# A change to a kernel

A Trainium2 kernel in Tile. Each change is traced through the code before it is run; then its result is given, and at the end why.

## The inputs

From the reference program:

~~~python
D_MODEL = 1024
BATCH = 1
SEQ = 2048
DEPTH = 1
DEC_BATCH = 8
DEC_SEQ = 16
PAST_LEN = 128
CHUNK = 64
GDN_HEADS = 4
GDN_HEAD_DIM = 128
GDN_WIDTH = GDN_HEADS * GDN_HEAD_DIM
SC_WIDTH = D_MODEL - GDN_WIDTH
GDN_CONV = 4
SC_CONV = 3
D_FF = -(-8 * D_MODEL // (3 * 256)) * 256
EPS = 1e-6
OFF_QKV = 3 * GDN_WIDTH
OFF_Z = OFF_QKV + GDN_WIDTH
OFF_B = OFF_Z + GDN_HEADS
OFF_A = OFF_B + GDN_HEADS
OFF_SB = OFF_A + SC_WIDTH
OFF_SC = OFF_SB + SC_WIDTH
IN_DIM = OFF_SC + SC_WIDTH
kernel_name = 'hybrid_gdn_shortconv_stream_step'
_drawn_inputs = setup_inputs
def setup_inputs(seed: int = 0) -> dict:
    key = jax.random.key(seed)
    ks = jax.random.split(key, 24)
    f32 = jnp.float32
    def nrm(k, shape, scale):
        return jax.random.normal(k, shape, f32) * scale
    def gain(k, shape):
        return 1.0 + 0.02 * jax.random.normal(k, shape, f32)
    dt = jnp.exp(jax.random.uniform(ks[9], (DEPTH, GDN_HEADS), f32, np.log(1e-3), np.log(1e-1)))
    return {
        'x_prompt': nrm(ks[0], (BATCH, SEQ, D_MODEL), 1.0),
        'x_sample': nrm(ks[1], (DEC_BATCH, DEC_SEQ, D_MODEL), 1.0),
        'cache_gdn_conv': nrm(ks[2], (DEPTH, DEC_BATCH, GDN_CONV - 1, 3 * GDN_WIDTH), 1.0),
        'state_gdn': nrm(ks[3], (DEPTH, DEC_BATCH, GDN_HEADS, GDN_HEAD_DIM, GDN_HEAD_DIM), 0.05),
        'cache_sc_conv': nrm(ks[4], (DEPTH, DEC_BATCH, SC_CONV - 1, SC_WIDTH), 1.0),
        'norm_mix_pre': gain(ks[5], (DEPTH, D_MODEL)),
        'w_in': nrm(ks[6], (DEPTH, D_MODEL, IN_DIM), D_MODEL ** -0.5),
        'conv_qkv_w': nrm(ks[7], (DEPTH, GDN_CONV, 3 * GDN_WIDTH), GDN_CONV ** -0.5),
        'a_log': jnp.log(jax.random.uniform(ks[8], (DEPTH, GDN_HEADS), f32, 1.0, 16.0)),
        'dt_bias': dt + jnp.log(-jnp.expm1(-dt)),
        'gdn_norm_w': gain(ks[10], (DEPTH, GDN_HEAD_DIM)),
        'conv_sc_w': nrm(ks[11], (DEPTH, SC_CONV, SC_WIDTH), SC_CONV ** -0.5),
        'w_o': nrm(ks[12], (DEPTH, D_MODEL, D_MODEL), D_MODEL ** -0.5),
        'norm_mix_post': gain(ks[13], (DEPTH, D_MODEL)),
        'norm_ffn_pre': gain(ks[14], (DEPTH, D_MODEL)),
        'w_gate': nrm(ks[15], (DEPTH, D_MODEL, D_FF), D_MODEL ** -0.5),
        'w_up': nrm(ks[16], (DEPTH, D_MODEL, D_FF), D_MODEL ** -0.5),
        'w_down': nrm(ks[17], (DEPTH, D_FF, D_MODEL), D_FF ** -0.5),
        'norm_ffn_post': gain(ks[18], (DEPTH, D_MODEL)),
    }
def setup_inputs(seed=0):
    import zlib
    import numpy as np
    out = dict(_drawn_inputs(seed))
    spreads = {}
    factors = {'gdn_norm_w': 5.744, 'norm_mix_post': 3.327, 'norm_ffn_pre': 3.429, 'norm_ffn_post': 5.037}
    for name, (base, spread) in spreads.items():
        noise = np.random.default_rng([zlib.crc32(name.encode()), seed]).standard_normal(out[name].shape)
        drawn = base * np.exp(spread * noise) if base else spread * noise
        out[name] = __import__('jax').numpy.asarray(drawn.astype(out[name].dtype))
    for name, factor in factors.items():
        out[name] = (out[name] * factor).astype(out[name].dtype)
    return out
~~~

## The kernel

This version passes the check below. Parts that the changes do not touch are left out, as marked.

~~~python
from contextlib import ExitStack
import numpy as np
import concourse.bass as bass
import concourse.tile as tile
from concourse import mybir
from concourse._compat import with_exitstack
F32 = mybir.dt.float32
F32R = mybir.dt.float32r
BF16 = mybir.dt.bfloat16
AF = mybir.ActivationFunctionType
ALU = mybir.AluOpType
PSUM = bass.MemoryType.PSUM
DRAM = bass.MemoryType.DRAM
P = 128
D = 1024
KD = D // P
# ... lines 17 to 19 left out
NT = 17
SAMPLE = 16
NS = 8
LS = 16
EPS = 1e-6
NEG = -1.0e30
GROUPS = [[0, 1, 2, 3], [4, 5, 6, 7], [8, 9, 10], [11, 12, 16], [13, 14, 15]]
PLACE = {t: (gi, i) for gi, g in enumerate(GROUPS) for i, t in enumerate(g)}
MAXT = max(len(g) for g in GROUPS)
W1 = MAXT * P
WF = max(W1, 2 * P + NS * (LS + 3))
# ... lines 31 to 36 left out
PLAN = {0: (13, 19, 21, 25, 31, 34, 38, 51, (66, 68, 70), 75),
# ... lines 38 to 43 left out
         {"k": (14, 14, 17, 17), "q": (28, 28, 31, 31), "v": (46, 46, 52, 52)})
TLS = True
O_SPLIT = 7
NPD, NPT, NPG = 3, 2, 2
NR, NKV, NACC = 3, 2, 3
# ... lines 49 to 56 stand in the diff
NDQ = 12
NDW = 21
FGROUPS = [list(range(0, 6)), list(range(6, 12)), list(range(12, 17))]
FPLACE = {t: (gi, i) for gi, g in enumerate(FGROUPS) for i, t in enumerate(g)}
FCHUNKS = [range(0, 4), range(4, 8), range(8, 12), range(12, 16), range(16, 22)]
FCH = {f: (ch, kk) for ch, c in enumerate(FCHUNKS) for kk, f in enumerate(c)}
# ... lines 63 to 81 left out
def kernel_body(
    ctx: ExitStack,
# ... lines 84 to 88 left out
    w_o,
# ... lines 90 to 104 left out
):
    nc = tc.nc
    V, A, G, T = nc.vector, nc.scalar, nc.gpsimd, nc.tensor
    const = ctx.enter_context(tc.tile_pool(name="const", bufs=1))
    dram = ctx.enter_context(tc.tile_pool(name="dram", bufs=1, space=DRAM))
    mixo = [dram.tile([P, H, P], F32, name=f"mixo{t}") for t in range(NT)]
    mixs = [dram.tile([P, 4, len(g) * P], F32, name=f"mixs{gi}") for gi, g in enumerate(GROUPS)]
    wsplit = [dram.tile([P, 2, KD, P], F32, name=f"wsplit{j}") for j in range(28)]
    hTd = [dram.tile([P, KD, len(g) * P], F32, name=f"hTd{gi}") for gi, g in enumerate(FGROUPS)]
# ... lines 114 to 119 stand in the diff
    half_eye = consts[:, 904:]
    ident, ones = cst[:, 0:128], cst[:, 128:256]
    vec = const.tile([P, 147], F32, name="vec")
    nc.scalar.dma_start(out=vec, in_=vecs)
# ... lines 124 to 129 left out
    def rstd(small, ss, n, scale, eps, tag):
        m = small.tile([P, n], F32, tag=tag[0] + "m", name=tag + "m")
        V.tensor_scalar(out=m, in0=ss, scalar1=scale, scalar2=eps, op0=ALU.mult, op1=ALU.add)
        r = small.tile([P, n], F32, tag=tag + "r", name=tag + "r")
        G.tensor_tensor(out=r, in0=m, in1=neghalf[:, :n], op=ALU.pow)
        return r
    def mm3(ps, pairs):
        n = len(pairs)
        for i, (l, r) in enumerate(pairs):
            T.matmul(ps, l, r, start=(i == 0), stop=(i == n - 1))
    ps_o, ps_a = ExitStack(), ExitStack()
    ps_p = ctx.enter_context(ExitStack())
    with ExitStack() as ph:
# ... lines 143 to 145 left out
        wk = ph.enter_context(tc.tile_pool(name="wk", bufs=1))
        small = ph.enter_context(tc.tile_pool(name="small", bufs=2))
# ... lines 148 to 155 left out
        masks = gp.tile([P, 648], F32, name="masks")
        tri_p, tri_s, blk_s, smask, neg_p, neg_s = (masks[:, a - 256:b - 256] for a, b in list(CONSTS.values())[2:])
        half = gp.tile([P, 4 * MAXT], F32, name="half")
        V.memset(half, 0.5)
# ... lines 160 to 166 stand in the diff
        hp = inner.enter_context(tc.tile_pool(name="hp", bufs=KD + NHX))
        wp = inner.enter_context(tc.tile_pool(name="wp", bufs=2))
        cp = inner.enter_context(tc.tile_pool(name="cp", bufs=2))
        h4 = lambda a: a.rearrange("p (h d) -> p h d", h=H)
# ... lines 171 to 176 left out
        G.memset(ones_r.bitcast(F32), 1.0)
        def diagonal(r, n):
# ... lines 179 to 183 left out
            for v in (rh.bitcast(F32), rl):
# ... lines 185 to 187 left out
                both.append(rg)
            return both
        def spread(both, n):
            c = n * P
            ps = tbank()
            for q, rg in enumerate(both):
                T.matmul(ps[:, :c], ones_r, rg[:, :c], start=not q, stop=bool(q))
            rb = small.tile([P, W1], F32, tag="rb", name="rb")
            A.copy(rb[:, :c], ps[:, :c])
            return rb
        def split(xk, k, c, hi, lo):
            h = hp.tile([P, W1], F32R, tag="hi", name="hi")
            l = hp.tile([P, W1], F32R, tag="lo", name="lo")
            mark["hi"] = A.activation(h[:, :c], xk[:, :c], AF.Copy, scale=g_pre[:, k:k + 1])
            V.scalar_tensor_tensor(l[:, :c], xk[:, :c], g_pre[:, k:k + 1],
                                   h[:, :c].bitcast(F32), op0=ALU.mult, op1=ALU.subtract)
            hi.append(h)
            lo.append(l)
        def x_rows_load(tiles, i, nx):
            if not i:
                nx["ss"] = small.tile([P, 2 * MAXT], F32, tag="xss", name="xss")
                nx["hi"], nx["lo"], nx["xk"] = [], [], []
            nx["xt"] = []
            for q in range(2):
                xt = cp.tile([P, W1], F32, tag="x", name="xt")
# ... lines 213 to 215 left out
        def x_rows(i, nx):
            for q, xt in enumerate(nx["xt"]):
                acc = nx["ss"][:, q * MAXT + i:q * MAXT + i + 1]
                with tc.issue_after(mark["A"].ins):
                    A.activation(xt, xt, AF.Square, accum_out=acc)
        def x_factors(tiles, nx):
            n = len(tiles)
            ss = nx["ss"]
# ... lines 224 to 240 left out
        wloads = []
        stores = []
        def weights(j, gi):
# ... lines 244 to 251 left out
            wr = wp.tile([P, KD, P], F32, tag="wr", name="wr", bufs=2)
            parts = 1 if wloads else 2
# ... lines 254 to 285 left out
        def flush(ins=None):
# ... lines 287 to 291 left out
        def conv_qkv(tiles, ci, ps, dst, rb):
# ... lines 293 to 296 left out
            acc = cp.tile([P, WF], F32, tag="acc", name="acc", bufs=NACC)
# ... lines 298 to 313 left out
            mark["V"] = taps(acc[:, :f], lambda d: R[:, d:d + f], w, 4)
# ... lines 315 to 331 left out
        def sm(nm, w=4 * MAXT):
            return small.tile([P, w], F32, tag=nm, name=nm)
        def finish_block(j, ps, g):
# ... lines 335 to 378 left out
            if kind == "H":
                cs = g["cs"]
                g["acc"] = acc = cp.tile([P, WF], F32, tag="acc", name="acc", bufs=NACC)
# ... lines 382 to 393 left out
                mark["V"] = taps(acc[:, :f], lambda d: u[:, d:d + f], w, 3)
            if kind == "B":
                acc = g["acc"]
                last = h == 3 and g["gi"] + 1 == len(GROUPS)
                yo = wk.tile([P, NS * P], F32, tag="st", name="yo", bufs=NST)[:, :W1] if last else cp.tile([P, W1], F32, tag="cs", name="yo")
# ... lines 399 to 497 left out
            grow = dram.tile([4 * MAXT, P], F32, name=f"grow{g['gi']}")
# ... lines 499 to 538 left out
        def solve_load(g):
            n = g["n"]
            As, Ts = (wk.tile([P, 1024], F32, tag=nm, name=nm) for nm in ("As", "Ts"))
            Ts = Ts[:, :512]
# ... lines 543 to 552 left out
            As = As[:, :1024].rearrange("p (j i) -> p j i", j=32)
            V.transpose(As.rearrange("p j i -> p i j"), pk.unsqueeze(2).broadcast_to([P, 32, 2, 4 * MAXT]))
            g.update(As=As, Ts=Ts.rearrange("p (i c) -> p i c", i=32))
        def solve(g, js):
            As, Ts = g["As"], g["Ts"]
# ... lines 558 to 565 left out
            utd = wk.tile([P, 1024], F32, tag="As", name="utd")
# ... lines 567 to 570 left out
        def level_a(g):
            n, npr, ud, td = g["n"], g["npr"], g["ud"], g["td"]
            ps = bank()
            for i in range(npr):
                for h in range(H):
                    q = (4 * i + h) * 32
                    for b in (0, 64):
                        r1, r2 = slice(b, b + 32), slice(b + 32, b + 64)
                        T.matmul(ps[r2, q:q + 32], AU[r1, i, h, r2], td[r1, i, h, :], start=True, stop=True)
            xs = wk.tile([P, 1024], F32, tag="Ts", name="xs")[:, :1024].rearrange("p (t h c) -> p t h c", t=MAXT, h=H)
# ... lines 581 to 588 left out
                    (V.tensor_copy if g["gi"] else A.copy)(U[r, :n, :, r], ud[r, :n])
            g["xs"] = xs
        def level_b(g):
            npr, ud, xs = g["npr"], g["ud"], g["xs"]
            ps = bank()
            for i in range(npr):
                for h in range(H):
                    q = (4 * i + h) * 32
                    for b in (0, 64):
                        r1, r2 = slice(b, b + 32), slice(b + 32, b + 64)
# ... lines 599 to 601 left out
            for b in (0, 64):
                r1, r2 = slice(b, b + 32), slice(b + 32, b + 64)
# ... lines 604 to 725 left out
            kz, qz = (wk.tile([P, 1024], F32, tag=tg, name=nm)[:, :32 * NS] for tg, nm in (("As", "kz"), ("Ts", "qz")))
# ... lines 727 to 735 left out
        def sample_head(g, i, h):
            c = slice(i * P, (i + 1) * P)
            st = wk.tile([P, NS, P], F32, tag="st", name="st", bufs=NST)
# ... lines 739 to 783 left out
        def plan(g, nx, events):
            gi, n, npr = g["gi"], g["n"], g["npr"]
            def at(t, f, *a):
                events.setdefault(t, []).append(lambda: f(*a))
# ... lines 788 to 790 left out
            rates, sums, decay, mask, norms, pairs, load, store, levels, chunks = PLAN[gi]
# ... lines 792 to 801 left out
            for b in range(4):
                at(load + 2 + 3 * b * (store - load - 2) // 13, solve, g, range(8 * b, min(31, 8 * b + 8)))
            at(store, solve_store, g)
            a, b, d = levels
            at(a, level_a, g)
            at(b, level_b, g)
            for step, t in enumerate((d, d + 2, d + 4)):
                at(t, level_cd, g, step)
            t = chunks
            if npr < n:
                at(t, sample_start, g, npr)
# ... lines 813 to 815 left out
                at(u + 10, lambda: out_norm(g, npr, smp["o"]))
                at(u + 17, lambda: out_turn(g, npr, smp["o"]))
# ... lines 818 to 820 left out
            if nx is not None:
                tiles = GROUPS[gi + 1]
                m = len(tiles)
                for i in range(m):
                    at(43 + 4 * i, x_rows_load, tiles, i, nx)
                    at(46 + 4 * i, x_rows, i, nx)
                b = 47 + 4 * m + (0 if gi else 3)
                at(b - 3, x_factors, tiles, nx)
                at(b, x_spread, tiles, nx)
                ts = [62, 65, 68, 69, 70, 71, 72, 73]
                for k in range(KD):
                    at(ts[k], x_load, tiles, k, nx)
                    if k < NHX:
                        at(max(ts[k], b) + 5, x_norm, tiles, k, nx)
                        at(max(ts[k], b) + 6, x_split, tiles, k, nx)
                    else:
                        at(max(ts[k], b) + 6, x_norm, tiles, k, nx)
            else:
# ... lines 839 to 844 stand in the diff
            early_m[:] = [vt, sz]
            gi, i = PLACE[0]
            with tc.issue_after(wloads[-1].ins):
                if q < 4:
                    c = slice(512 * (q % 2), 512 * (q % 2) + 512)
# ... lines 850 to 855 stand in the diff
            for k in range(NHX, KD):
                x_split(tiles, k, nx)
        region = ph.enter_context(ExitStack())
        region.enter_context(tc.manual_schedule(engines={mybir.EngineType.PE}))
# ... lines 860 to 865 left out
        G.memset(idle.bitcast(F32), 0.0)
# ... lines 867 to 869 left out
        for k in range(KD):
            raw = (U if k < 4 else AU)[:, k % 4].rearrange("p h c -> p (h c)")[:, :c]
            nc.sync.dma_start(out=raw, in_=xs0[k])
            raws.append(raw)
            if not k:
                fetch()
            split(raw, k, c, hi, lo)
        fetch()
        wba_after = mark["rest"]
        for k, raw in enumerate(raws):
            if k % 2:
                sq = cp.tile([P, W1], F32, tag="cs" if k < 4 else "vraw", name="sq", bufs=2 if k < 4 else NKV)
            else:
                sq = xbuf()
                sqs.append(sq)
            with tc.issue_after(mark["cast"].ins), tc.issue_after(mark["rest"].ins):
# ... lines 886 to 929 left out
        rg = diagonal(rx, n)
# ... lines 931 to 933 left out
        rb2 = wk.tile([P, NS, P], F32, tag="st", name="rb2", bufs=NST).rearrange("p s v -> p (s v)")[:, :W1]
# ... lines 935 to 943 left out
        for gi, tiles in enumerate(GROUPS):
# ... lines 945 to 990 left out
        pft = ps_p.enter_context(tc.tile_pool(name="pft", bufs=3, space=PSUM, reuse_waits="tile"))
        gpost = op.tile([P, D], F32, name="gpost")
        ojunk = op.tile([P, 512], BF16, name="ojunk")
        spare = [op.tile([P, D], F32, tag="hx", name="hx"), op.tile([P, KD, P], F32, tag="ht", name="ht"),
                 oa.tile([P, KD, P], F32, tag="mr", name="mr")]
        wo = {k: [oa.tile([P, D], F32R, name=f"{nm}{k}") for nm in ("woh", "wol")] for k in reversed(range(KD))}
        woh, wol = ([wo[k][q] for k in range(KD)] for q in range(2))
        ready_m = []
        def mix_split(v):
            mh = oa.tile([P, KD // 2, P], F32R, tag="mh", name="mh", bufs=3)
            ml = oa.tile([P, KD // 2, P], F32R, tag="ml", name="ml", bufs=3)
            A.copy(mh, v)
            V.tensor_sub(ml, v, mh.bitcast(F32))
            return mh, ml
        for k in range(KD):
            wh, wl = wo[k]
            if k < len(early_w):
                for q, v in enumerate(early_w[k]):
                    a, b = (h4(w[:, 512 * q:512 * q + 512]) for w in (wh, wl))
# ... lines 1010 to 1017 stand in the diff
                ready_m.append(mix_split(early_m[k]))
        for a, b in last_stores:
            nc.sync.dma_start(out=a, in_=b)
        nc.sync.dma_start(out=gpost, in_=rows_[0].partition_broadcast(P))
        def o_load(t):
            mr = None
            if t:
                m = oa.tile([P, KD, P], F32, tag="mr", name="mr") if t > 1 else spare[2]
# ... lines 1026 to 1029 left out
            xt = op.tile([P, D], F32, tag="xo", name="xo", bufs=2)
            nc.sync.dma_start(out=xt, in_=x[t])
            return mr, xt
        rows_in, omark = {0: o_load(0)}, {}
        def o_tile(t):
            mr, xt = rows_in.pop(t)
# ... lines 1036 to 1039 left out
            for kh in range(2):
                mh, ml = halves_m[kh]
                for j in range(4):
                    k = 4 * kh + j
                    for ci, (m_, w_) in enumerate(((mh, woh), (mh, wol), (ml, woh))):
                        for n in range(2):
                            T.matmul(pss[n], m_[:, j, :], w_[k][:, n * 512:(n + 1) * 512],
                                     start=(k == 0 and ci == 0), stop=(k == KD - 1 and ci == 2))
            ss = op.tile([P, 4], F32, tag="oss", name="oss", bufs=2)
            for n in range(2):
                A.activation(ojunk, pss[n], AF.Square, accum_out=ss[:, n:n + 1])
            V.tensor_add(ss[:, 0:1], ss[:, 0:1], ss[:, 1:2])
            r = rstd(op, ss[:, 0:1], 1, 1.0 / D, EPS, "ox")
# ... lines 1053 to 1055 left out
                omark["V"] = V.tensor_add(xt[:, c], xt[:, c], pss[n])
# ... lines 1057 to 1087 left out
    SUMS = ("sA", "sB", "sC", "sD")
    SUMF = range(12, 20, 2)
    def down_chunk(ch):
        c = len(FCHUNKS[ch]) // 2
        def load(q):
            r = []
            for f in (FCHUNKS[ch][2 * q], FCHUNKS[ch][2 * q + 1]):
                t = dr.tile([P, D], F32, tag="dr", name="dr", bufs=4)
                with tc.issue_after(wl[0].ins) if not dring else ExitStack():
                    nc.sync.dma_start(out=t, in_=w_dn[f])
                r += [t[:, :512], t[:, 512:]]
            return r
# ... lines 1100 to 1142 left out
    KH = KD // 2
    PARTS = ("B11", "T3", "T1", "T2", "B21", "T4", "B22")
    HW = max(len(g) for g in FGROUPS) * P // 2
    with ExitStack() as ph:
        ks = ctx.enter_context(tc.tile_pool(name="ks", bufs=1, reuse_waits="tile"))
# ... lines 1148 to 1157 left out
        def ffn_sums(gi, hs, fs, sums=None, ks=range(KH)):
            hw = len(FGROUPS[gi]) * P // 2
            t3, t2 = sums or ([], [])
            for k in ks:
                b11, b12, b21, b22 = blocks(gi, hs, k)
                t3.append(fs.tile([P, HW], F32, tag="t3", name="ft3", bufs=KH)[:, :hw])
                V.tensor_sub(t3[k], b22, b12)
                V.tensor_sub(b12, b12, b11)
                t2.append(fs.tile([P, HW], F32, tag="t2", name="ft2", bufs=KH)[:, :hw])
                V.tensor_sub(t2[k], b22, b12)
            return t3, t2
        def ffn_prep(gi, hs, sums=None, fs=None):
# ... lines 1170 to 1172 left out
            for nm in PARTS:
                for k in range(KH):
                    b11, b12, b21, b22 = blocks(gi, hs, k)
                    if nm == "T3" and not sums:
                        t3.append(ks.tile([P, 512], F32R, tag=SUMS[k], name="ft3").bitcast(F32)[:, :hw])
# ... lines 1178 to 1192 left out
        with tc.tile_pool(name="fs", bufs=1, reuse_waits="tile") as fs:
# ... lines 1194 to 1203 left out
        fe = ph.enter_context(tc.tile_pool(name="fe", bufs=1, reuse_waits="tile"))
# ... lines 1205 to 1209 left out
        def gu_weights(gi, f):
            pool = fb if (gi * NF + f) % 2 else fe
            rg = pool.tile([P, D], F32, tag="rg", name="rg")
            ru = pool.tile([P, D], F32, tag="ru", name="ru")
            a11, a12, a21, a22 = rg[:, :512], rg[:, 512:], ru[:, :512], ru[:, 512:]
            e0 = V if gi else G
            if gi and f < NSP:
                a11 = a12 = a22 = None
# ... lines 1218 to 1240 left out
        forder = [(gi, f) for gi in range(len(FGROUPS)) for f in range(NF)]
        fpend = []
        def ffetch(n=7):
            if n == 7 and not forder:
                return
            if not fpend or len(fpend[-1][2]) == 7:
                gi, f = forder.pop(0)
                fpend.append((gi, f, [], gu_weights(gi, f)))
            for _ in range(n):
                fpend[-1][2].append(next(fpend[-1][3]))
        def product(ps, w, b, first):
            wh, wl = w
            bh, bl = b
            hw = ps.shape[-1]
            for k in range(KH):
                c = slice(k * P, (k + 1) * P)
                for ci, (w_, b_) in enumerate(((wh, bh), (wh, bl), (wl, bh))):
                    T.matmul(ps, w_[:, c], b_[k][:, :hw], start=(first and k == 0 and ci == 0),
                             stop=(k == KH - 1 and ci == 2), skip_group_check=not first)
        def gu_start(gi, f, X):
            hw = len(FGROUPS[gi]) * P // 2
# ... lines 1262 to 1264 left out
            for b, w, nm in zip(banks, W, ("B11", "T3", "T1", "T2")):
                product(b, w, X[nm], True)
            return banks
        for t in range(O_SPLIT + len(PARTS), NT):
            if t == NT - 1:
                ffetch(NWE)
            o_tile(t)
        ps_a.close()
# ... lines 1273 to 1278 stand in the diff
            g_, f_, W, _ = fpend.pop(0)
            def ct(nm):
                return fb.tile([P, HW], F32, tag=nm, name=nm)[:, :hw]
            w = dict(zip(("A12", "A22", "S4"), W[4:]))
            b1, b3, b4, b2 = banks
            s1, s7, s5 = ct("m1"), ct("m7"), ct("m5")
            A.copy(s1, b1)
            A.copy(s7, b3)
            ins = A.copy(s5, b4)
            with tc.issue_after(ins.ins):
                while fstores and (f + 1 < NF or gi + 1 == len(FGROUPS)):
                    nc.scalar.dma_start(**fstores.pop(0))
            product(b1, w["A12"], X["B21"], False)
            product(b3, w["A22"], X["T4"], False)
            product(b4, w["S4"], X["B22"], False)
            ffetch()
            u2 = ct("u2")
            V.tensor_add(u2, s1, b2)
            (V if gi else G).tensor_tensor(out=s7, in0=s7, in1=s5, op=ALU.add)
# ... lines 1298 to 1301 left out
            (V if gi else G).tensor_tensor(out=s7, in0=s7, in1=u2, op=ALU.add)
            V.tensor_add(c12, u2, b4)
            gmark["A"] = A.activation(c12, c12, AF.Silu)
            ch, kk = FCH[f]
            q, c = kk // 2, len(FCHUNKS[ch]) // 2
            if kk % 2 == 0:
                a11 = fb.tile([P, HW], F32, tag="a11", name="a11", bufs=2)
                a21 = fb.tile([P, HW], F32, tag="a21", name="a21", bufs=2)
                held[gi] = a11, a21
                v1, v2 = a11[:, :hw], a21[:, :hw]
            else:
                a11, a21 = held[gi]
                pt = fb.tile([P, 6, HW], F32, tag="pt", name="pt")
                v1, v2 = pt[:, 3, :hw], pt[:, 4, :hw]
            V.tensor_mul(v1, c21, sg0)
            gmark["V"] = V.tensor_mul(v2, s7, c12)
# ... lines 1318 to 1323 stand in the diff
                with tc.issue_after(gmark["V"].ins) if f + 1 == NF and gi + 1 < len(FGROUPS) else ExitStack():
                    V.tensor_sub(pt[:, 1, :hw], a11, a21)
                V.tensor_sub(pt[:, 2, :hw], pt[:, 0, :hw], a11)
# ... lines 1327 to 1339 stand in the diff
            for f in range(NF):
                gate_up(gi, f, hid, gu_start(gi, f, hid))
                if (gi, f) == (0, 0):
                    omark["last"]()
                    ps_o.close()
                    fd = side.enter_context(tc.tile_pool(name="fd", bufs=1, reuse_waits="tile", side="right"))
                if f == 3 and gi + 1 < len(FGROUPS):
                    hload, hs = ffn_load(gi + 1, fd), []
                if gi + 1 < len(FGROUPS):
                    if 4 <= f < 4 + KD:
                        with tc.issue_after(wl[0].ins):
                            hs.append(next(hload))
                    if f in SUMF:
                        with tc.issue_after(gmark["V"].ins):
                            t3 = ffn_sums(gi + 1, hs, fd, t3 if f > SUMF[0] else None, [SUMF.index(f)])
                elif f == 2:
                    side.close()
                    dr = late.enter_context(tc.tile_pool(name="dr", bufs=1, reuse_waits="tile", side="right"))
                    c = len(FCHUNKS[0]) // 2
                    a = dr.tile([P, 2, c * P], F32, tag="ar0", name="ar0")
                    with tc.issue_after(wl[0].ins):
                        nc.sync.dma_start(out=a, in_=partd[0][0][0, :, 0:2].rearrange("p i q c -> p i (q c)"))
                    first_parts = [dr.tile([P, 2, c * P], F32R, name=f"as0{i}") for i in range(3)]
                elif f == 4:
                    with tc.issue_after(gmark["A"].ins), tc.issue_after(gmark["V"].ins):
                        for i, b in enumerate(first_parts[:2]):
                            A.copy(b[:, 0], a[:, i])
                            V.tensor_sub(b[:, 1], a[:, i], b[:, 0].bitcast(F32))
                    a = dr.tile([P, 2, c * P], F32, tag="ar0", name="ar0")
                    with tc.issue_after(wl[0].ins):
# ... lines 1370 to 1372 left out
                elif f == 7:
                    with tc.issue_after(gmark["A"].ins), tc.issue_after(gmark["V"].ins):
                        b = first_parts[2]
                        A.copy(b[:, 0], a[:, 0])
                        V.tensor_sub(b[:, 1], a[:, 0], b[:, 0].bitcast(F32))
                    prep_step(1)
                elif 10 <= f < 12 + NDR:
                    with tc.issue_after(gmark["A"].ins), tc.issue_after(gmark["V"].ins):
                        prep_step(1)
    with ExitStack() as ph:
        da = ph.enter_context(tc.tile_pool(name="da", bufs=1, reuse_waits="tile"))
        dn = ph.enter_context(tc.tile_pool(name="dn", bufs=1, reuse_waits="tile"))
        MC = max(len(c) for c in FCHUNKS)
        def acc_add(dst, ps, eng=V):
            return eng.tensor_tensor(out=dst, in0=dst, in1=ps, op=ALU.add)
        def rows(u):
            gi, j = u
            g, hw = FGROUPS[gi][0] * P, len(FGROUPS[gi]) * P // 2
            n = P if j < len(FGROUPS[gi]) // 2 else 64
            return [(g + j * P, n), (g + hw + j * P, n)]
        yr = y.rearrange("t p d -> (t p) d")
        def load_x2(xt, p0, r0, n):
            while n:
                t, o = divmod(r0, P)
# ... lines 1397 to 1409 stand in the diff
            a = da.tile([P, 4 * MC * P // 2], F32, tag="ar", name="ar", bufs=3)
            a = a[:, :(hi - lo) * n].rearrange("p (i c) -> p i c", c=n)
            (nc.gpsimd if front else nc.sync).dma_start(out=a, in_=src[:, lo:hi].rearrange("p i q c -> p i (q c)"))
            return [a[:, i] for i in range(hi - lo)]
        def product(ps, ch, a, i, start):
            c = len(FCHUNKS[ch]) // 2
            while (ch, i, c - 1) not in dring:
                prep_step(1)
# ... lines 1418 to 1432 stand in the diff
            for p0, (r0, n) in places:
                load_x2(xt, p0, r0, n)
            ss = dn.tile([P, 2], F32, tag="ss2", name="fss2", bufs=3)
            r = dn.tile([P, 1], F32, tag="fr", name="fr", bufs=3)
# ... lines 1437 to 1448 stand in the diff
                c = slice(512 * h, 512 * h + 512)
# ... lines 1450 to 1462 stand in the diff
            gi, j = u
            c = len(FCHUNKS[ch]) // 2
            end = ch == len(FCHUNKS) - 1
            src = partd[gi][ch][j]
            duo = pairs.index(u) < 2
            final = end and last
            ready = first_parts[:2] if (ch, u) == (0, pairs[0]) else first_parts[2:] if (ch, u) == (0, pairs[1]) else []
            if duo:
                parts = ready + load_parts(src, len(ready), 7 if len(ready) == 2 else 4, not ch)
                yield
            else:
                parts = load_parts(src, 0, 2) + load_parts(src, 2, 4)
            if u == pairs[1] and not ch or u != pairs[1] and ch or not duo:
                parts += load_parts(src, 4, 7)
            if u not in acc:
                acc[u] = dn.tile([P, 4, 512], F32, name=f"acc{gi}_{j}")
            a1, a3, a2, a4 = (acc[u][:, i] for i in range(4))
            b1, b2, b3, b4 = (fbank() for _ in range(4))
# ... lines 1481 to 1494 stand in the diff
                    else:
                        evac(dst, b, ch)
                elif i < 4:
                    ins = acc_add(a4, b)
                    if i < 3 or not final:
                        pace(ins)
                    else:
                        while todo:
                            todo.pop(0)()
                    if i == 3:
# ... lines 1505 to 1551 stand in the diff
                if duo:
                    yield
            yield
        def down_single(ch, u):
            src = lastd[ch]
            a1, a2 = load_parts(src, 0, 2)
            if u not in acc:
                acc[u] = [dn.tile([P, 512], F32, name=f"accs{h}") for h in range(2)]
            c1, c2 = acc[u]
            b1, b2 = fbank(), fbank()
            a1, a2 = split(a1, V), split(a2, V)
            product(b1, ch, a1, 0, True)
            product(b2, ch, a1, 1, True)
            end = ch == len(FCHUNKS) - 1
            ins = evac(c2, b1, ch)
# ... lines 1567 to 1573 stand in the diff
                square(0)
                todo.append(lambda: gain(0))
                pace(ins)
            product(b2, ch, a2, 6, False)
# ... lines 1578 to 1584 stand in the diff
        acc = {}
        for ch, chunk in enumerate(FCHUNKS):
            end = ch == len(FCHUNKS) - 1
            if ch == 2:
                gpo = dn.tile([P, D], F32, name="gpo")
                nc.sync.dma_start(out=gpo, in_=rows_[1].partition_broadcast(P))
                junk = dn.tile([P, 512], BF16, name="junkd")
            spare = 0 if end else NDW - 7 * (len(chunk) // 2) + 2
            duo = [down_pair(ch, u, False) for u in pairs[:2]]
            for i in (0, 1, 0, 0, 1, 1) + (0, 1) * 5 if not ch else (0, 1) * 8:
                next(duo[i])
            for d in duo:
                next(d, None)
            cast.clear()
            if not end:
                down_single(ch, single)
            for k, u in enumerate(pairs[2:], 2):
                if end and k == len(pairs) - 1:
                    down_single(ch, single)
                for _ in down_pair(ch, u, k == len(pairs) - 1):
                    pass
                if k <= 6:
                    prep_step(spare * (k - 1) // 5 - spare * (k - 2) // 5)
def pack(i):
    f = {k: np.asarray(v) for k, v in i.items()}
    a = {}
    a["x"] = np.concatenate([f["x_prompt"].reshape(16, P, D), f["x_sample"].reshape(1, P, D)])
    xt = a["x"].reshape(NT * P, D).T.reshape(KD, P, NT * P)
    a["xT"] = np.concatenate([xt[:, :, t * P:(t + 1) * P] for g in GROUPS for t in g], axis=2)
# ... lines 1614 to 1643 left out
def kernel(**inputs):
# ... lines 1645 to 1648 left out
    for name, a in pack(inputs).items():
        arrays[f"in_{name}"] = a
        args.append(nc.dram_tensor(f"in_{name}", a.shape, mybir.dt.from_np(a.dtype), kind="ExternalInput").ap())
    for name, shape in _OUTS:
        args.append(nc.dram_tensor(f"out_{name}", shape, F32, kind="ExternalOutput").ap())
# ... lines 1654 to 1667 left out
~~~

## The check

Each version is built for the chip and then run in the instruction-level simulator with its race detector on. The run must end, and the outputs must be finite and agree with the reference within bounds. A version can fail by a data race, a semaphore race, a deadlock, NaN or inf, wrong values, a read of memory that it has not written, or a refusal by the build. The simulator fills memory that was never written with NaN and refuses most reads of bytes that still belong to an earlier tile. Tile gives a tile its slot at its first write; tiles of one tag take their slots in the order in which the code first writes them, while other ready work may be reordered; a deadlock over slots is found when the kernel is built.

## Change 1, to the kernel above

~~~diff
--- before.py
+++ after.py
@@ -49,8 +49,10 @@
 XKB = 6
 NHX = 1
 NST = 3
+AHEAD = ("As", "Ts", "st", "st")
 NWB = 12
 NDA = 6
+NLOW = 4
 NDR = 4
 NWE = 4
 NSP = 2
@@ -114,6 +116,8 @@
     partd = [[dram.tile([len(g) // 2, P, 7, len(c) // 2, P], F32, name=f"partd{gi}_{ch}") for ch, c in enumerate(FCHUNKS)]
              for gi, g in enumerate(FGROUPS)]
     lastd = [dram.tile([P, 2, len(c) // 2, P], F32, name=f"lastd{ch}") for ch, c in enumerate(FCHUNKS)]
+    lowd = {gi: dram.tile([len(g) // 2, P, NLOW, len(FCHUNKS[-1]) // 2, P], F32, name=f"lowd{gi}")
+            for gi, g in enumerate(FGROUPS) if gi}
     fsplit = [dram.tile([P, 7, 2, 512], F32, name=f"fsplit{f}") for f in range(NF)]
     x2d = [dram.tile([P, D], F32, name=f"x2d{t}") for t in range(NT)]
     cst = const.tile([P, 256], F32, name="cst")
@@ -160,7 +164,7 @@
         U = gp.tile([P, MAXT, H, P], F32, name="U")
         AU = gp.tile([P, MAXT, H, P], F32, name="AU")
         mark = {}
-        early_w, early_m, last_stores = [], [], []
+        early_w, early_m, early_rows, last_stores = [], [], [], []
         inner = ph.enter_context(ExitStack())
         psg = inner.enter_context(tc.tile_pool(name="psg", bufs=NPG, space=PSUM))
         pso = inner.enter_context(tc.tile_pool(name="pso", bufs=8 - NPD - NPT - NPG, space=PSUM))
@@ -839,6 +843,8 @@
                 at(decay + 3, decay_load, g)
                 for q in range(6):
                     at(40 + 4 * q, ahead, g, q)
+                for k in range(2, 2 + len(AHEAD)):
+                    at(63 + 3 * k, ahead_row, k)
         def ahead(g, q):
             kt, vt, sz = (g[nm][:, :, MAXT - 1] if nm != "sz" else g[nm][:, :, W1 - P:] for nm in ("kt", "vt", "sz"))
             early_w[:] = [(U[:, MAXT - 1], AU[:, MAXT - 1]), (g["dt"][:, MAXT - 1], kt)]
@@ -850,6 +856,12 @@
                     nc.sync.dma_start(out=early_w[q // 2][q % 2], in_=w_o[q // 2, :, c].rearrange("p (h c) -> p h c", h=H))
                 else:
                     nc.sync.dma_start(out=early_m[q - 4], in_=mixs[gi][:, :, i * P:(i + 1) * P] if q > 4 else mixo[0])
+        def ahead_row(k):
+            tag = AHEAD[k - 2]
+            t = wk.tile([P, D], F32, tag=tag, name="wor", bufs=NST if tag == "st" else None)
+            with tc.issue_after(wloads[-1].ins):
+                nc.sync.dma_start(out=t, in_=w_o[k])
+            early_rows.append(t)
         def next_rows(gi, nx):
             tiles = GROUPS[gi]
             gate_parts(nx, len(tiles))
@@ -1010,8 +1022,11 @@
                     A.copy(a, v)
                     V.tensor_sub(b, v, a.bitcast(F32))
             else:
-                wr = op.tile([P, D], F32, tag="xo", name="wor", bufs=2)
-                nc.sync.dma_start(out=wr, in_=w_o[k])
+                if early_rows:
+                    wr = early_rows.pop(0)
+                else:
+                    wr = op.tile([P, D], F32, tag="xo", name="wor", bufs=2)
+                    nc.sync.dma_start(out=wr, in_=w_o[k])
                 A.copy(wh, wr)
                 V.tensor_sub(wl, wr, wh.bitcast(F32))
             if k < 2:
@@ -1273,6 +1288,8 @@
         fb = ph.enter_context(tc.tile_pool(name="fb", bufs=1, reuse_waits="tile"))
         side = ExitStack()
         ffetch(7 - NWE)
+        def low_end(gi):
+            return len(FCHUNKS[-1]) // 2 - (gi + 1 == len(FGROUPS))
         def gate_up(gi, f, X, banks):
             n = len(FGROUPS[gi])
             hw = n * P // 2
@@ -1318,6 +1335,16 @@
             if n % 2:
                 for vi, v in enumerate((v1, v2)):
                     fstores.append(dict(out=lastd[ch][:, kk % 2, q, vi * 64:vi * 64 + 64], in_=v[:, hw - 64:hw]))
+            if lows:
+                pgi, pq, pp = lows.pop()
+                pw = len(FGROUPS[pgi]) * P // 2
+                his = [fb.tile([P, HW], F32R, tag=nm, name="hi_" + nm, bufs=2) for nm in ("a11", "a21")]
+                with tc.issue_after(gmark["A"].ins), tc.issue_after(gmark["V"].ins):
+                    for i in range(NLOW):
+                        A.copy(his[i % 2][:, :pw], pp[:, i, :pw])
+                        G.tensor_tensor(out=pp[:, i, :pw], in0=pp[:, i, :pw], in1=his[i % 2][:, :pw].bitcast(F32), op=ALU.subtract)
+                for j in range(len(FGROUPS[pgi]) // 2):
+                    fstores.append(dict(out=lowd[pgi][j, :, :, pq, :], in_=pp[:, 0:NLOW, j * P:(j + 1) * P]))
             if kk % 2:
                 a11, a21, a12, a22 = a11[:, :hw], a21[:, :hw], v1, v2
                 V.tensor_add(pt[:, 0, :hw], a21, a22)
@@ -1327,13 +1354,15 @@
                 V.tensor_sub(pt[:, 5, :hw], pt[:, 2, :hw], a12)
                 for j in range(n // 2):
                     fstores.append(dict(out=partd[gi][ch][j, :, 1:7, q, :], in_=pt[:, :, j * P:(j + 1) * P]))
+                if gi and ch + 1 == len(FCHUNKS) and q < low_end(gi):
+                    lows.append((gi, q, pt))
             else:
                 fstores.append(dict(out=partd[gi][ch][:, :, 0, q, :].rearrange("j p c -> p j c"),
                                     in_=v1[:, :n // 2 * P].rearrange("p (j c) -> p j c", c=P)))
             if gi + 1 == len(FGROUPS) and f + 1 == NF:
                 while fstores:
                     nc.sync.dma_start(**fstores.pop(0))
-        held, first_parts, gmark, fstores = {}, [], {}, []
+        held, first_parts, gmark, fstores, lows = {}, [], {}, [], []
         for gi in range(len(FGROUPS)):
             if gi:
                 *_, hid = ffn_prep(gi, hs, t3)
@@ -1397,13 +1426,19 @@
                 m = min(n, P - o)
                 nc.sync.dma_start(out=xt[p0:p0 + m], in_=x2d[t][o:o + m])
                 p0, r0, n = p0 + m, r0 + m, n - m
-        def split(v, e, first=False):
+        def split(v, e, first=False, low=None):
             n = v.shape[-1]
             a = da.tile([P, 2, MC * P // 2], F32R, tag="as", name="as", bufs=NDA)
+            m = 0
+            if low is not None:
+                gi, j, i = low
+                m = low_end(gi) * P
+                nc.sync.dma_start(out=a[:, 1, :m].bitcast(F32), in_=lowd[gi][j, :, i].rearrange("p q c -> p (q c)")[:, :m])
             ins = A.copy(a[:, 0, :n], v)
             if first:
                 cast[:] = [ins]
-            e.tensor_tensor(out=a[:, 1, :n], in0=v, in1=a[:, 0, :n].bitcast(F32), op=ALU.subtract)
+            if m < n:
+                e.tensor_tensor(out=a[:, 1, m:n], in0=v[:, m:], in1=a[:, 0, m:n].bitcast(F32), op=ALU.subtract)
             return a
         def load_parts(src, lo, hi, front=False):
             n = src.shape[-2] * P
@@ -1418,15 +1453,19 @@
             for q in range(c):
                 w = dring[ch, i, q]
                 for ci, (x_, y_) in enumerate(((0, 0), (0, 1), (1, 0))):
-                    T.matmul(ps, a[:, x_, q * P:(q + 1) * P], w[y_], start=(start and q == 0 and ci == 0),
-                             stop=(q == c - 1 and ci == 2), skip_group_check=True)
-        todo = []
+                    ins = T.matmul(ps, a[:, x_, q * P:(q + 1) * P], w[y_], start=(start and q == 0 and ci == 0),
+                                   stop=(q == c - 1 and ci == 2), skip_group_check=True)
+            return ins
+        todo, mark_f = [], {}
         def pace(ins):
             for _ in range(2):
                 if todo:
                     with tc.issue_after(ins.ins):
                         if todo.pop(0)():
                             break
+        def behind(f, *a):
+            with tc.issue_after(mark_f["V"].ins):
+                f(*a)
         def finish(v, places, first=0, m=None, front=nc.sync):
             m = m or v
             xt = dr.tile([P, D], F32, tag="dr", name="xr", bufs=4)
@@ -1437,12 +1476,9 @@
             def square(h):
                 A.activation(junk, v[h], AF.Square, scale=D ** -0.5, accum_out=ss[:, h:h + 1])
             def gain(h):
-                ins = V.tensor_mul(m[h], v[h], gpo[:, 512 * h:512 * h + 512])
-                if h == first:
-                    ins = V.tensor_scalar_add(ss[:, h:h + 1], ss[:, h:h + 1], EPS)
-                mark_f["V"] = ins
+                mark_f["V"] = V.tensor_mul(m[h], v[h], gpo[:, 512 * h:512 * h + 512])
             def factor():
-                mark_f["V"] = V.tensor_add(ss[:, 0:1], ss[:, 0:1], ss[:, 1:2])
+                mark_f["V"] = V.scalar_tensor_tensor(ss[:, 0:1], ss[:, 0:1], EPS, ss[:, 1:2], op0=ALU.add, op1=ALU.add)
                 G.tensor_tensor(out=r, in0=ss[:, 0:1], in1=neghalf[:, 0:1], op=ALU.pow)
                 return True
             def scale(h):
@@ -1450,13 +1486,9 @@
                 mark_f["V"] = V.scalar_tensor_tensor(xt[:, c], m[h], r, xt[:, c], op0=ALU.mult, op1=ALU.add)
                 for p0, (r0, n) in places:
                     (front if h == first else nc.sync).dma_start(out=yr[r0:r0 + n, c], in_=xt[p0:p0 + n, c])
-            return square, gain, factor, scale
-        mark_f = {}
-        def behind(f, *a):
-            with tc.issue_after(mark_f["V"].ins):
-                f(*a)
-        def ends(first, gain, factor, scale):
-            return [factor, lambda: scale(first), lambda: scale(1 - first)]
+            def end():
+                return [factor, lambda: scale(first), lambda: scale(1 - first)]
+            return square, gain, factor, scale, end
         def evac(dst, ps, ch):
             return A.copy(dst, ps) if ch == 0 else acc_add(dst, ps)
         def down_pair(ch, u, last):
@@ -1481,14 +1513,17 @@
             steps = ((b1, True, a4), (b2, True, a4), (b3, True, a4), (b4, True, a4), (b1, False, a1), (b2, False, a2), (b3, False, a3))
             if end:
                 r1, r2 = rows(u)
-                spare = acc[pairs[0]] if final else None
-                square2, gain2, factor2, scale2 = finish((a2, a4), [(0, r2)], 1, final and (spare[:, 0], spare[:, 1]))
-            for i in (0, 1, 2, 3, 5, 4, 6) if end else range(7):
+                done = acc[pairs[0]] if final else None
+                square2, gain2, factor2, scale2, end2 = finish((a2, a4), [(0, r2)], 1, final and (done[:, 0], done[:, 1]))
+            for i in (0, 1, 2, 3, 5, 4, 6) if final else range(7):
                 b, mid, dst = steps[i]
                 if i == 3 and len(parts) == 4:
                     parts += load_parts(src, 4, 7)
                 e = V if i in ((0,) if end else (0, 3)) or (duo and not ch and len(ready) < 2) else G
-                product(b, ch, ready[i] if i < len(ready) else split(parts[i], e, duo and not ch), i, mid)
+                low = (gi, j, i - 1) if end and gi and 1 <= i <= NLOW else None
+                a = ready[i] if i < len(ready) else split(parts[i], e, duo and not ch, low)
+                with tc.issue_after(pe.ins) if final and i > 3 and i != 5 else ExitStack():
+                    pe = product(b, ch, a, i, mid)
                 if not end:
                     if dst is a4 and i:
                         acc_add(a4, b)
@@ -1505,47 +1540,44 @@
                         V.tensor_sub(a2, a4, a2)
                         mark_f["V"] = V.tensor_sub(a3, a4, a3)
                         square2(1)
-                        square1, gain1, factor1, scale1 = finish((a1, a3), [(0, r1)], 0, final and (spare[:, 2], spare[:, 3]),
-                                                                 nc.scalar if final else nc.sync)
+                        square1, gain1, factor1, scale1, end1 = finish((a1, a3), [(0, r1)], 0, final and (done[:, 2], done[:, 3]),
+                                                                       nc.scalar if final else nc.sync)
                         if final:
                             behind(gain2, 1)
                         else:
                             todo.append(lambda: gain2(1))
-                elif final and i == 5:
-                    with tc.issue_after(mark_f["V"].ins):
-                        mark_f["V"] = V.tensor_sub(a2, a2, b)
-                    square2(0)
-                    behind(gain2, 0)
-                    behind(factor2)
-                elif final and i == 4:
-                    with tc.issue_after(mark_f["V"].ins):
-                        mark_f["V"] = acc_add(a1, b)
-                    square1(0)
-                    behind(gain1, 0)
-                    behind(scale2, 1)
                 elif final:
                     with tc.issue_after(mark_f["V"].ins):
-                        mark_f["V"] = V.tensor_sub(a3, a3, b)
-                    square1(1)
-                    behind(gain1, 1)
-                    behind(factor1)
-                    behind(scale2, 0)
-                    behind(scale1, 0)
-                    behind(scale1, 1)
-                elif i == 5:
-                    ins = V.tensor_sub(a2, a2, b)
-                    square2(0)
-                    todo.extend([lambda: gain2(0), *ends(1, gain2, factor2, scale2)])
-                    pace(ins)
+                        mark_f["V"] = acc_add(a1, b) if i == 4 else V.tensor_sub(dst, dst, b)
+                    if i == 5:
+                        square2(0)
+                        behind(gain2, 0)
+                        behind(factor2)
+                    elif i == 4:
+                        square1(0)
+                        behind(scale2, 1)
+                        behind(gain1, 0)
+                    else:
+                        square1(1)
+                        behind(gain1, 1)
+                        behind(factor1)
+                        behind(scale2, 0)
+                        behind(scale1, 0)
+                        behind(scale1, 1)
                 elif i == 4:
                     ins = acc_add(a1, b)
                     square1(0)
                     todo.append(lambda: gain1(0))
                     pace(ins)
+                elif i == 5:
+                    ins = V.tensor_sub(a2, a2, b)
+                    square2(0)
+                    todo.extend([lambda: gain2(0), *end2()])
+                    pace(ins)
                 else:
                     ins = V.tensor_sub(a3, a3, b)
                     square1(1)
-                    todo.extend([lambda: gain1(1), *ends(0, gain1, factor1, scale1)])
+                    todo.extend([lambda: gain1(1), *end1()])
                     pace(ins)
                 if last:
                     prep_step(c)
@@ -1567,7 +1599,7 @@
             if end:
                 pace(ins)
                 r1, r2 = rows(u)
-                square, gain, factor, scale = finish(acc[u], [(0, r1), (64, r2)])
+                square, gain, factor, scale, ends = finish(acc[u], [(0, r1), (64, r2)])
             product(b1, ch, a2, 4, False)
             ins = evac(c1, b1, ch)
             if end:
@@ -1578,7 +1610,7 @@
             ins = acc_add(c2, b2)
             if end:
                 square(1)
-                todo.extend([lambda: gain(1), *ends(0, gain, factor, scale)])
+                todo.extend([lambda: gain(1), *ends()])
                 pace(ins)
         pairs = [(gi, j) for gi, g in enumerate(FGROUPS) for j in range(len(g) // 2)]
         single = (len(FGROUPS) - 1, len(FGROUPS[-1]) // 2)
~~~

### Trace

1. Hunks in order.
   - Constants: `AHEAD` (wk tags As, Ts, st, st) and `NLOW = 4`.
   - DRAM tiles `lowd[1]` [3,P,4,3,P] and `lowd[2]` [2,P,4,3,P].
   - `early_rows`; events at 69, 72, 75 and 78 that load `w_o[2..5]` into wk tiles. The O phase pops them.
   - `low_end(gi)`: 3 for gi 1, 2 for gi 2.
   - `gate_up`: a `lows` block that takes tags a11/a21 (bufs=2), overwrites `pp[:, 0:4]` in place and appends lowd stores to `fstores`. `lows.append((gi, q, pt))` on odd kk of the last chunk.
   - `split(..., low)`: a DMA fills the low half from lowd, and the subtract covers only `m:n`.
   - `product` returns its last matmul; `behind` and `mark_f` move up.
   - `finish`: EPS moves into `factor`, and `end` is returned.
   - `down_pair`: order 4,5 except when final; an `issue_after(pe.ins)`; the final branches are merged. `down_single` uses `ends()`.

2. Early rows. Is k matched to its row? `early_w` has two entries, so the else branch starts at k=2. Pops give w_o[2],[3],[4],[5]; k=6 and 7 use "xo". Sizes: As and Ts are [P,1024] and st is [P,8,128], each 4096 bytes, equal to [P,D]. No growth. The rows match.

3. Do the wk slots come free, and does anything need them later? The last group is [13,14,15], so `npr == n` and its own plan has neither `sample_start` nor kz/qz. "As" is taken by `solve_load` and utd, "Ts" by `solve_load` and xs. With `st`, bufs=3: two rows plus the single `yo` make three. PLAN[4] is left out, so whether every As/Ts first write precedes events 69 and 72 cannot be settled. The lines that close wk relative to the O phase are left out too. This place stays open without a finding.

4. Low values. Is index i right? partd rows 1:7 hold pt[0:6], so part i is pt[i-1]. `low = (gi, j, i - 1)` for i=1..4 reads lowd row 0..3, that is pt[0..3]. The high part is an `A.copy` to F32R of the same fp32 bytes in both places. Widths: gi=1 has m=384 and n=384, so no subtract remains; gi=2 has m=256 and `v[:, 256:384]` is subtracted. The low half is fully covered.

5. Which trips run? NF = 2816/128 = 22, and the last chunk is f=16..21. For gi=1, `lows` is filled at f=17 (q0), 19 (q1) and 21 (q2), and popped at f=18, f=20 and (2,0). For gi=2, it is filled at 17 and 19 and popped at 18 and 20. Every lowd column that is read is written. The pop stands before the odd-kk append, so no entry is popped on its own trip.

6. In-place overwrite of pt against the partd stores. Stores appended at f=17 are issued in `gate_up(…,18)` after `s5`, before the `lows` block in the code. The G subtract is thus a later write after a tracked DMA read. For gi=1, f=21 the partd stores are issued at (2,0), still before that pop. This order holds.

7. Lifetime of pt. `pt = fb.tile([P, 6, HW], F32, tag="pt", name="pt")` has no bufs argument and the pool has bufs=1, so there is one slot. Each lowd store must be issued before the next pt is first written.
   - First trip: pt(1,17); lows at (1,18) append three stores; `gate_up(1,19)` flushes them near its start, then allocates pt. Fine.
   - Next: pt(1,19); lows at (1,20) append `lowd[1][j, :, :, 1, :]` for j=0..2 with `in_=pp[...]`, where pp is pt(1,19).
   - `gate_up(1,21)`: the flush condition is `f + 1 < NF or gi + 1 == len(FGROUPS)`, that is 22 < 22 or 2 == 3. Both are false, so nothing is flushed.
   - Then kk=5 is odd: a new pt is made and `V.tensor_mul(v1, c21, sg0)` writes `pt[:, 3]`.
   
   The stores of pt(1,19) are issued only in `gate_up(2,0)`. The only slot is still owed a read that comes later in the program.

8. Did the old code have this shape? Before the change, f=20 left only stores of a11/a21 and lastd views in `fstores`. Those tags have bufs=2, and f=21 allocates neither. The deferral over f=21 was harmless. The lowd stores are the first deferred readers of a pt while the next pt is made.

9. Does the wait close into a cycle? v1(1,21) waits for the release of pt(1,19), and that waits for the DMAs. The DMAs carry `tc.issue_after(ins.ins)` with ins = `A.copy(s5, b4)` of (2,0). That copy first-writes an "m5" tile, also one slot, so it waits for every reader of the "m5" tile before it. Just ahead of it, `A.copy(s7, b3)` of (2,0) needs "m7", whose last reader in (1,21) is `V.tensor_mul(v2, s7, c12)`. That instruction writes the same blocked pt. So the s7 copy is certainly blocked too, and the stores escape only if the s5 copy is scheduled ahead of it. If c12 or c21 reuses s5 or depends on it to the end, the loop is hard: pt → DMA → s5 copy → m5 → the multiplies → pt. The four lines that define c12, c21 and sg0 are left out, as is most of `ffn_prep`, which feeds b4 of (2,0).

10. Other trips. pt(1,21) is popped at (2,0) and flushed at (2,1) before that trip's pt. pt(2,19) is popped at (2,20) and flushed at (2,21), because `gi + 1 == len(FGROUPS)` holds. Only the (1,20)/(1,21) crossing is bad.

11. The `his` tiles. At (1,20): A20 takes one a11 slot. The other, already released, takes his20. At (2,0): a11(2,0), then his0 after A20's store is flushed. No further loop.

12. End phase. `factor` computes (ss0 + EPS) + ss1, so EPS enters once; both squares precede it. In a non-final pair the pops run: i=4 pops gain2(1), gain1(0); i=5 pops gain2(0), factor2; i=6 pops two scales; the other four go in the next pair. The live "xr" tiles stay within 4 and ss2/fr within 3. In the final pair `done` is written after `while todo` drains. `pe` is set at i=0 before its first read at i=4. The values hold.

13. Weighing. The numbers, indices and end sequence stand. The fault is slot ownership: single-slot pt, a reader deferred past the next first write by the skipped flush at (1,21), and placed behind an ACT copy of (2,0). The build is expected to find a deadlock over pt. Some doubt remains, because a reordering that lets only the s5 copy through would escape it and the c12 lines are absent. The early rows' As/Ts timing is a second, weaker risk of the same kind.

Verdict before the run: it deadlocks (chance of passing: 36 in 100).

### Result

The version deadlocked.

~~~text
DeadlockException: Deadlock detected!
Tile ru_18324 (needed by I-18326, InstDMACopy from kernel.py::1236) is waiting for a slot of tag 'ru' (without tag= or offset=, a tile's tag is its name) of pool 'fe' (bufs=1); all of that tag's slots are held by ru_18045.
Tile rg_18460 (needed by I-18462, InstDMACopy from kernel.py::1235) is waiting for a slot of tag 'rg' (without tag= or offset=, a tile's tag is its name) of pool 'fb' (bufs=1); all of that tag's slots are held by rg_18181.
Tile ru_18461 (needed by I-18463, InstDMACopy from kernel.py::1236) is waiting for a slot of tag 'ru' (without tag= or offset=, a tile's tag is its name) of pool 'fb' (bufs=1); all of that tag's slots are held by ru_18182.
Tile pt_17679 (needed by I-17680, InstTensorTensor from kernel.py::1333) is waiting for a slot of tag 'pt' (without tag= or offset=, a tile's tag is its name) of pool 'fb' (bufs=1); all of that tag's slots are held by pt_17408.
Tile m7_17855 (needed by I-17858, InstTensorCopy from kernel.py::1303) is waiting for a slot of tag 'm7' (without tag= or offset=, a tile's tag is its name) of pool 'fb' (bufs=1); all of that tag's slots are held by m7_17611.
Tile m5_17856 (needed by I-17859, InstTensorCopy from kernel.py::1304) is waiting for a slot of tag 'm5' (without tag= or offset=, a tile's tag is its name) of pool 'fb' (bufs=1); all of that tag's slots are held by m5_17671.
Tile u2_18065 (needed by I-18066, InstTensorTensor from kernel.py::1313) is waiting for a slot of tag 'u2' (without tag= or offset=, a tile's tag is its name) of pool 'fb' (bufs=1); all of that tag's slots are held by u2_17919.
Tile fbank_18083 (needed by I-18087, InstMatmult from kernel.py::1273) is waiting for a slot of tag 't' of pool 'pft' (bufs=3); all of that tag's slots are held by fbank_17802, fbank_17803, fbank_17804.
[cut]
~~~

## Trying a fix

Steps 7 and 9 found it: `pt_17679`, wanted by I-17680, is f=21's tile; `pt_17408` is pt(1,19), whose `lowd` stores wait unissued. `m7_17855` (I-17858) and `m5_17856` (I-17859) are the (2,0) copies ahead of their issue. The message is cut.

~~~diff
--- before.py
+++ after.py
@@ -1304,5 +1304,5 @@
             ins = A.copy(s5, b4)
             with tc.issue_after(ins.ins):
-                while fstores and (f + 1 < NF or gi + 1 == len(FGROUPS)):
+                while fstores and (f + 1 < NF or gi):
                     nc.scalar.dma_start(**fstores.pop(0))
             product(b1, w["A12"], X["B21"], False)
~~~

Trip (1,21) now issues the `lowd` stores of pt(1,19) before it writes its own `pt`; group 0 keeps its deferral and has no low stores. Every later `pt` already has a flush before it, and a11(1,20) is freed earlier. No space is added. The open risks are a fault hidden behind the deadlock, such as the DMA of low values into `a[:, 1, :m].bitcast(F32)` or the order in the final pair. Chance of passing: 76 in 100.

The patched version deadlocked.

~~~text
DeadlockException: Deadlock detected!
Tile xr_24091 (needed by I-24092, InstDMACopy from kernel.py::1427) is waiting for a slot of tag 'dr' of pool 'dr' (bufs=4); all of that tag's slots are held by xr_23847, xr_23868, xr_23953, xr_23976.
Tile fss2_23978 (needed by I-24009, InstActivation from kernel.py::1477) is waiting for a slot of tag 'ss2' of pool 'dn' (bufs=3); all of that tag's slots are held by fss2_23849, fss2_23870, fss2_23955.
If the tiles on a line above must be live at the same time, raise bufs= for their tag or give some of them another tag.
  line 1686, in kernel: with tile.TileContext(nc, schedule_with_timeline_sim=TLS) as tc:
~~~

### A second try, on top of the first

The first fault is gone: no `pt` line remains, and one that it hid shows. In the last chunk the duo's four `finish` calls match the held `xr_23847`, `xr_23868`, `xr_23953` and `xr_23976`. Each brings an `ss2` tile: `fss2_23849`, `fss2_23870` and `fss2_23955` fill bufs=3, and I-24009, the second pair's `square1(0)`, needs `fss2_23978`. The change's order 4, 5 for non-final pairs puts that square before either pair's `square2(0)` and `factor2`, whose pow read is what frees a slot. With 5 first, the first pair's `factor2` came earlier. `xr_24091`, likely the third pair's, only follows. Four `ss2` tiles must live together; bufs=4 supplies that and keeps the new order. `xr` already has four slots, and `fr` is first written in `factor`, so three suffice.

~~~diff
--- before.py
+++ after.py
@@ -1472,5 +1472,5 @@
             for p0, (r0, n) in places:
                 load_x2(xt, p0, r0, n)
-            ss = dn.tile([P, 2], F32, tag="ss2", name="fss2", bufs=3)
+            ss = dn.tile([P, 2], F32, tag="ss2", name="fss2", bufs=4)
             r = dn.tile([P, 1], F32, tag="fr", name="fr", bufs=3)
             def square(h):
~~~

All four squares of the duo then find a slot. `factor2` and the two scales of the first pair are popped by its step 5 and the second pair's step 5, so a `dr` slot comes free for the third pair. Later pairs, the single and the final pair hold fewer. The cost is one tile of two floats per partition. What the simulator makes of the low values and the final order is still unseen. Chance of passing: 75 in 100.

The patched version passed the check.

The run confirms both patches together. The first alone deadlocked, the second was not run alone, and nothing ran on a chip. They cure both slot loops. Given up: group 1's flush deferral at f=21, for the high stores too, and one small tile of space. By the count below, order 5, 4 for the first two pairs would mend the second at another place; this was not run. "All four squares of the duo" is false: eight square calls write four `ss2` tiles.

## Why change 1 failed

The rule that decides is that a tile keeps its slot until its last reader is done; the messages name the slots and their holders, and the code gives the readers. Before the change, the stores that `fstores` carried over f=21 read only a11, a tag of two slots of which that trip takes none, so skipping the flush did no harm. With `while fstores and (f + 1 < NF or gi):` the readers of pt(1,19) are issued before that trip's new `pt`.

The second fault follows the same rule. Two interleaved pairs call `finish` four times. Every square also writes the one tile `junk`, so the squares keep their program order and the first pair's `square2(0)` cannot pass a blocked square ahead of it. Whether three `ss2` slots suffice therefore depends on whether a `square2(0)` is queued before the fourth tile's first square. The old order 5, 4 put it there: the first pair's step 5 queued its `square2(0)`, the second pair's step 5 popped the first pair's `factor2`, and its step 4 made the fourth tile's first write. The new order 4, 5 turns this round, and four slots hold all four tiles at once.

On a chip. The build stops while the instructions are being ordered, so no program exists and nothing reaches a chip.

The trace in hindsight. Step 7 decided the first fault, with the skipped flush at (1,21), and step 9 closed the loop.

Step 8 is wrong in "left only stores of a11/a21 and lastd views": for groups 0 and 1, n = 6, so `if n % 2:` adds no lastd store, and even kk stores only `v1`, which is a11. Its conclusion stands.

Step 9 rested on the left-out c12/c21 lines. The first message shows the s5 copy itself blocked, which likely settles that doubt.

Step 12 missed the second fault. Its "ss2/fr within 3" is false for `ss2`: it walked one pair alone, while the first two pairs are interleaved and share `todo`, so that four `ss2` tiles live together. The "xr" count of four was right; it did not count the weight rows of the same tag, and the patched version passed with four slots. Step 13 repeats the error where it says that the "end sequence" stands.

Step 3's As/Ts doubt rested on left-out lines. The patched version leaves the early rows as they were and passed.

To carry over. When a change adds a store to a deferred list, walk every trip on which the list's flush is conditional. Check that the store comes before the next first write that needs its tile's slot, or else that nothing the store waits for needs that write. When a change reorders the steps of interleaved generators, count the live tiles of each tag over all of them together, not over one alone.
